# A change to a kernel

A Trainium2 kernel in Tile. Each change is traced through the code before it is run; then its result is given, and at the end why.

## The inputs

From the reference program:

~~~python
D_MODEL = 1024
BATCH = 1
SEQ = 512
DEPTH = 2
CHUNK = 64
N_MIXERS = 2
POOL_WINDOWS = (2, 4, 8, 16)
POOL_GROUPS = len(POOL_WINDOWS)
POOL_GW = D_MODEL // POOL_GROUPS
N_HEADS = 16
HEAD_DIM = D_MODEL // N_HEADS
LEFT_CHUNKS = 8
BAND_CHUNKS = LEFT_CHUNKS + 1
BAND = BAND_CHUNKS * CHUNK
REL_CLIP = 256
D_FF = 2816
CONV_W = 3
N_A = (DEPTH + 1) // 2
N_B = DEPTH // 2
EPS = 1e-6
kernel_name = "hybrid_pool_chunkattn_convffn"
_drawn_inputs = setup_inputs
def setup_inputs(seed: int = 0) -> dict:
    key = jax.random.key(seed)
    ks = jax.random.split(key, 16)
    f32 = jnp.float32
    D, F = D_MODEL, D_FF
    nrm = lambda k, shape, s: jax.random.normal(k, shape, f32) * s
    return {
        "x": nrm(ks[0], (BATCH, SEQ, D), 1.0),
        "mix_norm": 1.0 + nrm(ks[1], (DEPTH, D), 0.02),
        "ffn_norm": 1.0 + nrm(ks[2], (DEPTH, D), 0.02),
        "pool_w": nrm(ks[3], (N_A, POOL_GROUPS, POOL_GW, POOL_GW), POOL_GW ** -0.5),
        "pool_b": nrm(ks[4], (N_A, D), 0.02),
        "pool_scale": 1.0 + nrm(ks[5], (N_A, D), 0.1),
        "attn_wqkv": nrm(ks[6], (N_B, D, 3 * D), D ** -0.5),
        "attn_q_norm": 1.0 + nrm(ks[7], (N_B, HEAD_DIM), 0.02),
        "attn_k_norm": 1.0 + nrm(ks[8], (N_B, HEAD_DIM), 0.02),
        "attn_rel_bias": nrm(ks[9], (N_B, N_HEADS, 2 * REL_CLIP + 1), 0.1),
        "attn_wo": nrm(ks[10], (N_B, D, D), D ** -0.5),
        "ffn_w_gate": nrm(ks[11], (DEPTH, D, F), D ** -0.5),
        "ffn_w_val": nrm(ks[12], (DEPTH, D, F), D ** -0.5),
        "ffn_conv_w": nrm(ks[13], (DEPTH, CONV_W, F), CONV_W ** -0.5),
        "ffn_conv_b": nrm(ks[14], (DEPTH, F), 0.02),
        "ffn_w_out": nrm(ks[15], (DEPTH, F, D), F ** -0.5),
    }
def setup_inputs(seed=0):
    import zlib
    import numpy as np
    out = dict(_drawn_inputs(seed))
    spreads = {}
    factors = {'mix_norm': 3.529,
     'ffn_norm': 3.197,
     'pool_b': 2.811,
     'attn_q_norm': 8.0,
     'attn_k_norm': 8.0,
     'attn_rel_bias': 6.862,
     'ffn_conv_b': 4.829}
    for name, (base, spread) in spreads.items():
        noise = np.random.default_rng([zlib.crc32(name.encode()), seed]).standard_normal(out[name].shape)
        drawn = base * np.exp(spread * noise) if base else spread * noise
        out[name] = __import__('jax').numpy.asarray(drawn.astype(out[name].dtype))
    for name, factor in factors.items():
        out[name] = (out[name] * factor).astype(out[name].dtype)
    return out
~~~

## The kernel

This version passes the check below.

~~~python
from contextlib import ExitStack
import concourse.bass as bass
import concourse.tile as tile
from concourse import mybir
from concourse._compat import with_exitstack
from concourse.masks import make_identity
F32 = mybir.dt.float32
F32R = mybir.dt.float32r
AF = mybir.ActivationFunctionType
OP = mybir.AluOpType
PSUM = bass.MemoryType.PSUM
P = 128
S = 512
D = 1024
KD = D // P
F = 2816
NF = F // P
H = 16
HD = 64
NPAIR = H // 2
TT = S // P
WINDOWS = (2, 4, 8, 16)
PADW = 16
BANDW = P + PADW
EPS = 1e-6
CLIP = 256
RLEN = 639
NEG = -1e30
LAG = 2
BB = 2
AB = 3
HALF = S // 2
GROUPS = ((0, 6), (12, 5))
ONDVE = (1, 2, 3)
WARM = 24
BANKS = {"PQ": 2, "SS": 4}
C_MIXN = (0, 8)
C_FFNN = (16, 24)
C_PB, C_PS = 32, 40
C_CW = (48, 48 + 4 * NF)
C_QN = 48 + 8 * NF
C_KN = C_QN + 1
NCOL = C_KN + 1
@with_exitstack
def trunk(ctx: ExitStack, tc: tile.TileContext, xt, xT, cols, band, edge, poolw, gv, wout, wqk, wv, wo, rel, out):
    nc = tc.nc
    consts = ctx.enter_context(tc.tile_pool(name="consts", bufs=1))
    wp = ctx.enter_context(tc.tile_pool(name="wp", bufs=3))
    act = ctx.enter_context(tc.tile_pool(name="act", bufs=1))
    tmp = ctx.enter_context(tc.tile_pool(name="tmp", bufs=1))
    dram = ctx.enter_context(tc.tile_pool(name="dram", bufs=1, space=bass.MemoryType.DRAM))
    ps = ctx.enter_context(tc.tile_pool(name="ps", bufs=1, space=PSUM))
    X = [act.tile([P, S], F32, name=f"X{k}") for k in range(KD)]
    set1 = [act.tile([P, S], F32R, name=f"one{k}") for k in range(2 * KD)]
    set2 = [act.tile([P, S], F32R, name=f"two{k}") for k in range(2 * KD)]
    def psum(tag, name, bufs=2):
        return ps.tile([P, S], F32, name=name, tag=tag, bufs=bufs)
    def g_tile(name):
        return tmp.tile([P, S], F32, name=name, tag="g", bufs=6)
    def split(raw, hi, lo, eng=None):
        nc.scalar.activation(hi, raw, AF.Copy)
        (eng or nc.vector).tensor_sub(lo, raw, hi.bitcast(F32))
    def split_scaled(src, scale, hi, lo):
        nc.scalar.activation(hi, src, AF.Copy, scale=scale)
        nc.vector.scalar_tensor_tensor(lo, src, scale, hi.bitcast(F32), op0=OP.mult, op1=OP.subtract)
    def load_split(src, n, name, pool=None, eng=None):
        raw = wp.tile([P, 1024], F32, name=f"{name}_r", tag="wr")
        if pool:
            hi, lo = (pool.tile([P, n], F32R, name=f"{name}_{c}") for c in "hl")
        else:
            hi, lo = (wp.tile([P, 1024], F32R, name=f"{name}_{c}", tag=f"w{c}", bufs=2) for c in "hl")
        nc.sync.dma_start(raw[:, :n] if len(src.shape) == 2 else raw.rearrange("p (a b) -> p a b", a=src.shape[1]), src)
        split(raw[:, :n], hi[:, :n], lo[:, :n], eng)
        return hi, lo
    def mm3(o, sh, sl, mh, ml, first, last):
        yield nc.tensor.matmul(o, sh, mh, start=first, stop=False)
        yield nc.tensor.matmul(o, sh, ml, start=False, stop=False)
        yield nc.tensor.matmul(o, sl, mh, start=False, stop=last)
    def run(steps):
        for _ in steps:
            pass
    def rsqrt(a, y, t):
        nc.scalar.activation(t, a, AF.Ln)
        nc.scalar.activation(y, t, AF.Exp, scale=-0.5)
        nc.vector.scalar_tensor_tensor(t, y, -0.5, y, op0=OP.mult, op1=OP.mult)
        nc.vector.tensor_mul(t, t, a)
        nc.vector.scalar_tensor_tensor(y, t, 1.5, y, op0=OP.add, op1=OP.mult)
    def small(name, n, tag="nw"):
        return tmp.tile([P, n], F32, name=name, tag=f"{tag}{n}", bufs=4)
    def sumsq(k, acc, name):
        sq = g_tile(f"{name}_sq{k}") if k else acc
        nc.scalar.activation(sq, X[k], AF.Square)
        if k:
            nc.gpsimd.tensor_add(acc, acc, sq)
    def frame_rstd(acc, name):
        st = psum("P", f"{name}_st")
        for t in range(TT):
            nc.tensor.matmul(st[:, t:t + 1], acc[:, t * P:(t + 1) * P], ones, start=True, stop=True)
        a, y, t_ = (small(f"{name}_{c}", TT) for c in "ayt")
        nc.vector.tensor_scalar(a, st[:, :TT], 1.0 / D, EPS, op0=OP.mult, op1=OP.add)
        rsqrt(a, y, t_)
        return y
    def on_all(y, name):
        rb = psum("S", f"{name}_rb", 4)
        for t in range(TT):
            nc.tensor.transpose(rb[:, t * P:(t + 1) * P], y[:, t:t + 1].to_broadcast([P, P]), ident)
        R = big.tile([P, S], F32, name=f"{name}_R", tag="R")
        nc.vector.tensor_copy(R, rb)
        return R
    def acc_tile(name):
        return big.tile([P, S], F32, name=f"{name}_acc", tag="R")
    def first_weights(l, pool=None):
        return [load_split(gv[l, 0, i], 1024, f"gv{l}_0_{i}", pool, nc.gpsimd if i and l else None) for i in range(2)]
    with tc.tile_pool(name="start", bufs=1) as sp:
        nc.scalar.preload_act_table_set("natural_log_exp_and_others")
        XT = [sp.tile([P, D], F32, name=f"xt{t}") for t in range(TT)]
        for t in range(TT):
            nc.sync.dma_start(XT[t], xt[t])
        col = consts.tile([P, NCOL], F32, name="col")
        edg = consts.tile([PADW, 4, PADW], F32, name="edg")
        bd = sp.tile([P, 4, BANDW], F32, name="bd")
        nc.scalar.dma_start(bd, band)
        nc.scalar.dma_start(edg, edge)
        nc.scalar.dma_start(col, cols)
        ones = consts.tile([P, 1], F32, name="ones")
        nc.vector.memset(ones, 1.0)
        ident = consts.tile([P, P], F32, name="ident")
        make_identity(nc, ident)
        warm = psum("S", "warm", 4)
        for i in range(WARM):
            nc.tensor.matmul(warm[:, :P], ident, ident, start=True, stop=True)
        bdr = [sp.tile([P, S], F32R, name=f"bdr{g}") for g in range(4)]
        for g in range(4):
            nc.gpsimd.memset(bdr[g][:, :P].bitcast(F32), 0.0)
            nc.gpsimd.memset(bdr[g][:, P + BANDW:].bitcast(F32), 0.0)
        for g in range(4):
            nc.gpsimd.tensor_copy(bdr[g][:, P:P + BANDW], bd[:, g, :])
        h0 = sp.tile([PADW, D], F32, name="h0")
        rs0 = []
        for half in range(2):
            ss, a, y, t_ = (small(f"n0{half}_{c}", 2) for c in "sayt")
            junk = [sp.tile([P, D], mybir.dt.bfloat16, name=f"junk{half}_{c}", tag=f"junk{c}") for c in range(2)]
            t = 2 * half
            nc.scalar.activation(junk[0], XT[t], AF.Square, accum_out=ss[:, 0:1])
            nc.vector.tensor_tensor_reduce(out=junk[1], in0=XT[t + 1], in1=XT[t + 1], scale=1.0, scalar=0.0,
                                           op0=OP.mult, op1=OP.add, accum_out=ss[:, 1:2])
            nc.vector.tensor_scalar(a, ss, 1.0 / D, EPS, op0=OP.mult, op1=OP.add)
            rsqrt(a, y, t_)
            rs0.append(y)
        nc.gpsimd.tensor_mul(h0, XT[0][:PADW], rs0[0][:PADW, 0:1].to_broadcast([PADW, D]))
        for b in range(2):
            for t in range(TT):
                i = 2 * t + b
                split_scaled(XT[t][:, b * S:(b + 1) * S], rs0[t // 2][:, t % 2:t % 2 + 1], set2[i], set2[KD + i])
        pw = []
        for g in range(4):
            nc.sync.dma_start(X[2 * g], xT[:, 2 * g, :])
            nc.sync.dma_start(X[2 * g + 1], xT[:, 2 * g + 1, :])
            pw.append(load_split(poolw[:, g, :], 512, f"pw{g}", sp))
        first = first_weights(0)
        bs = consts.tile([P, KD], F32, name="bs")
        nc.gpsimd.tensor_mul(bs, col[:, C_PB:C_PB + KD], col[:, C_PS:C_PS + KD])
        for k in range(KD):
            nc.gpsimd.tensor_add(X[k], X[k], bs[:, k:k + 1].to_broadcast([P, S]))
        for k0 in (0, 4):
            o = {k: psum("S", f"y{k}", 4) if k0 else psum("PQ"[k % 2], f"y{k}") for k in range(k0, k0 + 4)}
            for u0, ts in ((0, (0, 1)), (2, (1, 2, 3))):
                for k in o:
                    f = slice(k % 4 * P, (k % 4 + 1) * P)
                    oc = o[k][:, u0 * P:(u0 + 2) * P]
                    for part in (0, KD):
                        for t in ts:
                            m = bdr[k // 2][:, (1 + u0 - t) * P:(3 + u0 - t) * P]
                            nc.tensor.matmul(oc, set2[part + 2 * t + k // 4][:, f], m, start=part + t == ts[0],
                                             stop=part > 0 and t == ts[-1] and u0 > 0)
                    if u0 == 0:
                        nc.tensor.matmul(o[k][:, :PADW], h0[:, k * P:(k + 1) * P], edg[:, k // 2, :], start=False, stop=True)
                    else:
                        split_scaled(o[k], col[:, C_MIXN[0] + k:C_MIXN[0] + k + 1], set1[k], set1[KD + k])
        for g in range(4):
            hi, lo = (w[:, :512].rearrange("p (c d) -> p c d", c=2) for w in pw[g])
            for j in range(2):
                k = 2 * g + j
                o = psum("PQ"[k % 2], f"po{k}")
                for c in range(2):
                    s = slice(j * P, (j + 1) * P)
                    run(mm3(o, hi[:, c, s], lo[:, c, s], set1[2 * g + c], set1[KD + 2 * g + c], c == 0, c == 1))
                nc.vector.scalar_tensor_tensor(X[k], o, col[:, C_PS + k:C_PS + k + 1], X[k], op0=OP.mult, op1=OP.add)
        rdram = dram.tile([H, RLEN], F32, name="rdram")
        rs = sp.tile([H, RLEN], F32, name="rs")
        nc.scalar.dma_start(rs[:, :384], rel[:, CLIP + 1 - P:])
        nc.gpsimd.tensor_scalar(rs[:, :384], rs[:, :384], -1.0, None, op0=OP.mult)
        nc.gpsimd.tensor_copy(rs[:, 384:], rs[:, 383:384].to_broadcast([H, RLEN - 384]))
        nc.gpsimd.dma_start(rdram, rs)
        gq = consts.tile([P, 2], F32, name="gq")
        nc.gpsimd.tensor_scalar(gq[:, 0:1], col[:, C_QN:C_QN + 1], -0.125, None, op0=OP.mult)
        nc.gpsimd.tensor_copy(gq[:, 1:2], col[:, C_KN:C_KN + 1])
    def prepare(XS, c, name):
        acc = acc_tile(name)
        for k in range(KD):
            split_scaled(X[k], col[:, c + k:c + k + 1], XS[k], XS[KD + k])
        for k in range(KD):
            sumsq(k, acc, name)
        return acc
    def ffn(l, first, pool):
        XS, free = (set1, set2) if l == 0 else (set2, set1)
        acc = prepare(XS, C_FFNN[l], f"f{l}")
        R = None
        def hidden(f):
            nonlocal R
            pgv = []
            for i in range(2):
                hi, lo = load_split(gv[l, f, i], 1024, f"gv{l}_{f}_{i}") if f else first[i]
                o = psum("PQ"[i], f"gv{l}_{f}_{i}")
                for k in range(KD):
                    s = slice(k * P, (k + 1) * P)
                    run(mm3(o, hi[:, s], lo[:, s], XS[k], XS[KD + k], k == 0, k == KD - 1))
                pgv.append(o)
            if f == 0:
                R = on_all(frame_rstd(acc, f"f{l}"), f"f{l}")
            pg, pv = pgv
            cw = [col[:, C_CW[l] + 4 * f + j:C_CW[l] + 4 * f + j + 1] for j in range(4)]
            a = pool.tile([P, 2 + S], F32, name=f"a{f}", tag="a", bufs=2)
            c = g_tile(f"c{f}")
            s_ = g_tile(f"s{f}")
            u = g_tile(f"u{f}")
            nc.gpsimd.memset(a[:, :2], 0.0)
            nc.vector.tensor_mul(a[:, 2:], pg, R)
            nc.scalar.activation(c, a[:, 2:], AF.Identity, scale=cw[2], bias=cw[3])
            nc.vector.scalar_tensor_tensor(c, a[:, 1:1 + S], cw[1], c, op0=OP.mult, op1=OP.add)
            nc.vector.scalar_tensor_tensor(c, a[:, 0:S], cw[0], c, op0=OP.mult, op1=OP.add)
            silu = nc.scalar.activation(s_, c, AF.Silu)
            if l == 0 and f == NF - 1:
                with tc.issue_after(silu.ins):
                    nc.scalar.preload_act_table_set("natural_log_exp_and_others")
            nc.gpsimd.tensor_mul(s_, s_, R)
            nc.vector.tensor_mul(u, pv, s_)
            return u
        slots = [free[:KD], free[KD:]]
        for c in range(2):
            old = [w[c][:, h * S:(h + 1) * S] for w in first for h in range(2)] if l else []
            slots[c] = slots[c] + [pool.tile([P, S], F32R, name=f"u{c}{j}") for j in range(21 - KD - len(old))] + old
        def forms(i, u0, u1):
            (b11, b12), (b21, b22) = ((u[:, :HALF], u[:, HALF:]) for u in (u0, u1))
            t12, t34 = g_tile(f"t12_{i}"), g_tile(f"t34_{i}")
            t1, t2, t3, t4 = t12[:, :HALF], t12[:, HALF:], t34[:, :HALF], t34[:, HALF:]
            nc.vector.tensor_sub(t1, b12, b11)
            nc.vector.tensor_sub(t2, b22, t1)
            nc.vector.tensor_sub(t3, b22, b12)
            nc.vector.tensor_sub(t4, b21, t2)
            where = {}
            for j, (raw, names) in enumerate(((u1, ("b21", "b22")), (t12, ("t1", "t2")), (t34, ("t3", "t4")))):
                hi, lo = (slots[c][3 * i + j] for c in range(2))
                split(raw, hi, lo)
                for q, name in enumerate(names):
                    where[name] = tuple(x[:, q * HALF:(q + 1) * HALF] for x in (hi, lo))
            fs = slice(i % 2 * HALF, (i % 2 + 1) * HALF)
            hi, lo = (slots[c][18 + i // 2][:, fs] for c in range(2))
            split(b11, hi, lo)
            where["b11"] = hi, lo
            return where
        def project(b, m, fm):
            n = m * P
            for dp in range(KD // 2):
                A = {}
                for j, ij in enumerate((3, 2, 0, 1)):
                    A[ij] = t = (wp.tile([P, 1024], F32, name=f"A{ij}", tag="wr") if j % 2 == 0 else
                                 pool.tile([P, 6 * P], F32, name=f"A{ij}", tag="ar", bufs=2))
                    nc.sync.dma_start(t[:, :n], wout[l, dp, :, (2 * b + ij * m) * P:(2 * b + (ij + 1) * m) * P])
                def total(eng, op, x, y, name):
                    t = pool.tile([P, 6 * P], F32, name=name, tag="as", bufs=AB)
                    eng.tensor_tensor(t[:, :n], x[:, :n], y[:, :n], op=op)
                    return t
                d0, d1 = X[2 * dp], X[2 * dp + 1]
                d00, d01, d10, d11 = d0[:, :HALF], d0[:, HALF:], d1[:, :HALF], d1[:, HALF:]
                banks = iter("PQSPQSS")
                def product(w, name):
                    if name in ("t2", "t1", "b22"):
                        hi, lo = (pool.tile([P, 6 * P], F32R, name=f"{name}_{c}", tag=f"b{c}", bufs=BB) for c in "hl")
                    else:
                        hi, lo = (wp.tile([P, 1024], F32R, name=f"{name}_{c}", tag=f"w{c}", bufs=2) for c in "hl")
                    split(w[:, :n], hi[:, :n], lo[:, :n])
                    tag = next(banks)
                    o = psum(tag, f"st_{name}", 4 if tag == "S" else 2)[:, :HALF]
                    for i in range(m):
                        s = slice(i * P, (i + 1) * P)
                        run(mm3(o, hi[:, s], lo[:, s], *fm[i][name], i == 0, i == m - 1))
                    return o
                def add(eng, into, o):
                    eng.tensor_add(into, into, o)
                s1 = total(nc.gpsimd, OP.add, A[2], A[3], "s1")
                s2 = total(nc.vector, OP.subtract, s1, A[0], "s2")
                s3 = total(nc.gpsimd, OP.subtract, A[0], A[2], "s3")
                p1 = product(A[0], "b11")
                add(nc.vector, d00, p1)
                p6 = product(s2, "t2")
                u23 = g_tile("u23")
                u2, u3 = u23[:, :HALF], u23[:, HALF:]
                nc.scalar.activation(u3, p1, AF.Copy)
                nc.vector.tensor_add(u2, u3, p6)
                add(nc.gpsimd, d01, u2)
                p7 = product(s3, "t3")
                nc.vector.tensor_add(u3, u2, p7)
                both = d1.rearrange("p (h t) -> p h t", h=2)
                nc.gpsimd.tensor_add(both, both, u3[:, None, :].to_broadcast([P, 2, HALF]))
                p5 = product(s1, "t1")
                add(nc.vector, d01, p5)
                add(nc.vector, d11, p5)
                s4 = total(nc.vector, OP.subtract, A[1], s2, "s4")
                add(nc.vector, d00, product(A[1], "b21"))
                add(nc.vector, d01, product(s4, "b22"))
                add(nc.vector, d10, product(A[3], "t4"))
                if l == 1 and b + 2 * m == NF:
                    for d in (2 * dp, 2 * dp + 1):
                        for fs in (slice(HALF, S), slice(0, HALF)):
                            nc.sync.dma_start(out[d * P:(d + 1) * P, fs], X[d][:, fs])
        for b, m in GROUPS:
            fm = []
            for i in range(m):
                u0 = hidden(b + i)
                u1 = hidden(b + m + i)
                fm.append(forms(i, u0, u1))
            project(b, m, fm)
    def attention():
        XS = set1
        acc = prepare(XS, C_MIXN[1], "n1")
        O2 = [big.tile([P, S], F32, name=f"o2_{p}") for p in range(NPAIR)]
        PT = [[[big.tile([P, 2, 2 * m + 2, P], F32R, name=f"pt{b}{m}{c}") for c in "hl"] for m in range(2)]
              for b in range(2)]
        for b in range(2):
            for m in range(2):
                for c in range(2):
                    nc.gpsimd.memset(PT[b][m][c][:, 0, 2 * m + 1, :].bitcast(F32), 0.0)
        V = {}
        def products(ov, w, name, at_six=None):
            for kk in range(4):
                hi, lo = load_split(w[kk], 1024, f"{name}_{kk}")
                for c in range(2):
                    k = 2 * kk + c
                    s = slice(c * S, (c + 1) * S)
                    for t in range(TT):
                        q = slice(t * P, (t + 1) * P)
                        yield from mm3(ov[t], XS[k][:, q], XS[KD + k][:, q], hi[:, s], lo[:, s], k == 0, k == KD - 1)
                if kk == 2 and at_six:
                    at_six()
        def project(c, banks="PQ"):
            nonlocal rcol
            ov = [psum(banks[t // 2], f"qk{c}_{t}", BANKS[banks]) for t in range(TT)]
            yield from products(ov, wqk[c], f"wqk{c}", (lambda: keep(range(4))) if c == 3 else None)
            if c == 0:
                rcol = frame_rstd(acc, "n1")
                nc.vector.scalar_tensor_tensor(r2, rcol, 1.0 / HD, rcol, op0=OP.mult, op1=OP.mult)
            ss, a, y, t_ = (small(f"qk{c}_{v}", 8 * TT) for v in "sayt")
            s3, a3, y3 = (v.rearrange("p (t h) -> p t h", t=TT) for v in (ss, a, y))
            for t in range(TT):
                Z[c, t] = z = big.tile([P, 8, HD], F32, name=f"z{c}_{t}", tag="z", bufs=4)
                sq = g_tile(f"zs{c}_{t}")
                nc.scalar.activation(sq, ov[t], AF.Square)
                nc.scalar.activation(z.rearrange("p h d -> p (h d)"), ov[t], AF.Copy)
                nc.vector.tensor_reduce(s3[:, t, :], sq.rearrange("p (h d) -> p h d", d=HD), axis=mybir.AxisListType.X, op=OP.add)
            nc.vector.tensor_mul(a3, s3, r2[:, :, None].to_broadcast([P, TT, 8]))
            nc.vector.tensor_scalar(a, a, EPS, None, op0=OP.add)
            rsqrt(a, y, t_)
            nc.vector.tensor_mul(y3, y3, rcol[:, :, None].to_broadcast([P, TT, 8]))
            for t in range(TT):
                nc.gpsimd.tensor_mul(Z[c, t], Z[c, t], y3[:, t, :, None].to_broadcast([P, 8, HD]))
        def values(half, banks):
            ov = [psum(banks[t // 2], f"v{half}_{t}", BANKS[banks]) for t in range(TT)]
            yield from products(ov, wv[half], f"wv{half}")
            for t in range(TT):
                for hh in range(2):
                    V[t, 2 * half + hh] = vt = set2[(t * 2 + half) * 2 + hh].rearrange("p (h a d) -> p h a d", h=4, a=2)
                    v4 = ov[t][:, hh * 256:(hh + 1) * 256].rearrange("p (h d) -> p h d", d=HD)
                    for e in range(2):
                        split_scaled(v4[:, e::2, :], rcol[:, t:t + 1], vt[:, e::2, e, :], vt[:, e::2, 1 - e, :])
        def output(ps_):
            p0, p1 = ps_[0], ps_[-1] + 1
            n = (p1 - p0) * P
            for d in range(KD):
                nd = D // n
                if d % nd == 0:
                    hi, lo = load_split(wo[d:d + nd, :, p0 * P:p1 * P].rearrange("d p m -> p d m"), D, f"wo{d}_{p0}")
                o = psum("PQ"[d % 2], f"wo{d}_{p0}")
                for p in ps_:
                    s = slice(d % nd * n + (p - p0) * P, d % nd * n + (p - p0 + 1) * P)
                    yield from mm3(o, hi[:, s], lo[:, s], XS[p], XS[KD + p], p == p0, p == p1 - 1)
                nc.vector.tensor_add(X[d], o, X[d])
        def keep(ps_):
            for p in ps_:
                split(O2[p], XS[p], XS[KD + p])
        def outputs():
            yield from output(range(4))
            keep((4, 5))
            yield from output((4, 5))
        def channel_major(p, i):
            zt = psum("S", f"zt{p}_{i}", 4)
            for t in range(TT):
                j = 4 * i + 2 * (p % 2)
                nc.tensor.transpose(zt[:, t * P:(t + 1) * P], Z[p // 2, t][:, j:j + 2, :].rearrange("p h d -> p (h d)"), ident)
            zh = big.tile([P, S], F32R, name=f"zh{p}_{i}", tag="zqk", bufs=8)
            zl = big.tile([P, S], F32R, name=f"zl{p}_{i}", tag="zqk", bufs=8)
            split_scaled(zt, gq[:, i:i + 1], zh, zl)
            QK[p, i] = zh, zl
        def scores(h, t):
            p, e = divmod(h, 2)
            (qh, ql), (kh, kl) = QK[p, 0], QK[p, 1]
            hs = slice(e * HD, (e + 1) * HD)
            if t == 0:
                BT[h] = B = big.tile([P, S], F32, name=f"B{h}", tag="B", bufs=2)
                base = rdram[h, :]
                nc.gpsimd.dma_start(B, bass.AP(tensor=base.tensor, offset=base.offset, ap=[[1, P], [1, S]]))
                nc.gpsimd.memset(B[:HD, :HD], -NEG)
            n = (t + 1) * P
            nw = max(n, 256)
            sc = psum("S", f"sc{h}_{t}", 4)
            run(mm3(sc[:, :nw], qh[hs, t * P:n], ql[hs, t * P:n], kh[hs, :nw], kl[hs, :nw], True, True))
            SM[h, t] = s_ = big.tile([P, S], F32, name=f"sb{h}_{t}", tag="sb", bufs=4)
            mx = tmp.tile([P, 3], F32, name=f"mx{h}_{t}", tag="mx", bufs=4)
            nc.vector.tensor_tensor_reduce(out=s_[:, :n], in0=sc[:, :n], in1=BT[h][:, :n][:, ::-1], scale=1.0,
                                           scalar=3e38, op0=OP.add, op1=OP.min, accum_out=mx[:, 0:1])
            nc.scalar.activation(s_[:, :n], s_[:, :n], AF.Exp, scale=-1.0, bias=mx[:, 0:1], accum_out=mx[:, 1:2])
            nc.vector.reciprocal(mx[:, 2:3], mx[:, 1:2])
            if t in ONDVE:
                nc.vector.tensor_scalar(s_[:, :n], s_[:, :n], mx[:, 2:3], None, op0=OP.mult)
            else:
                nc.scalar.activation(s_[:, :n], s_[:, :n], AF.Copy, scale=mx[:, 2:3])
        def turn(h, t):
            n = (t + 1) * P
            s_ = SM.pop((h, t))
            tp = psum("S", f"tp{h}_{t}", 4)
            for j in range(t + 1):
                nc.tensor.transpose(tp[:, j * P:(j + 1) * P], s_[:, j * P:(j + 1) * P], ident)
            ph, pl = (x[:, t % 2, :t + 1, :].rearrange("p j q -> p (j q)") for x in PT[h % 2][t // 2])
            split(tp[:, :n], ph, pl)
        def mix(h, m):
            p, e = divmod(h, 2)
            hs = slice(e * HD, (e + 1) * HD)
            fs = slice(256 * m, 256 * (m + 1))
            oo = psum("S", f"oo{h}_{m}", 4)
            for j in range(2 * m + 2):
                vv = V[j, h // 4][:, h % 4].rearrange("p a d -> p (a d)")
                for c in range(2):
                    nc.tensor.matmul(oo[:, :256], vv, PT[e][m][c][:, :, j, :],
                                     start=j == 0 and c == 0, stop=j == 2 * m + 1 and c == 1)
            ob = g_tile(f"ob{h}_{m}")
            other = slice(HD - e * HD, 2 * HD - e * HD)
            nc.scalar.activation(ob[hs, :256], oo[other, :256], AF.Copy)
            nc.vector.tensor_add(O2[p][hs, fs], oo[hs, :256], ob[hs, :256])
        Z, QK, BT, SM = {}, {}, {}, {}
        rcol, r2 = None, small("r2", TT)
        run(project(0, "SS"))
        run(values(0, "PQ"))
        for i in range(2):
            channel_major(0, i)
        run(values(1, "SS"))
        tiles_ = [(h, t) for h in range(H) for t in range(TT)]
        nb = len(tiles_)
        fillers = [(project(1), 96, -3, 8), (project(2), 96, 8, 24), (project(3), 96, 24, 40), (outputs(), 144, 40, nb + LAG + 6)]
        with tc.manual_schedule(engines={mybir.EngineType.PE}):
            cur, done = 0, 0
            def fill(upto):
                nonlocal cur, done
                while cur < len(fillers):
                    g, n, a, b = fillers[cur]
                    due = n * (upto - a) / (b - a)
                    while done < min(due, n):
                        next(g)
                        done += 1
                    if upto < b:
                        return
                    run(g)
                    cur, done = cur + 1, 0
            fill(0)
            for i in range(nb + LAG + 2):
                steps = []
                if i < nb:
                    steps.append(lambda: scores(*tiles_[i]))
                if i % 8 in (5, 6) and i + 3 < nb:
                    steps.append(lambda: channel_major(i // 8 + 1, i % 8 - 5))
                j = i - LAG
                if 0 <= j < nb:
                    steps.append(lambda: turn(*tiles_[j]))
                j2 = j - 1
                if 0 <= j2 < nb and j2 % 2:
                    steps.append(lambda: mix(tiles_[j2][0], tiles_[j2][1] // 2))
                for x, step in enumerate(steps):
                    step()
                    fill(i + (x + 1) / len(steps))
            fill(nb + LAG + 6)
        keep((6, 7))
        return output((6, 7))
    with tc.tile_pool(name="b0", bufs=1) as big:
        ffn(0, first, big)
    with tc.tile_pool(name="ba", bufs=1) as big:
        rest = attention()
    with tc.tile_pool(name="b1", bufs=1) as big:
        first = first_weights(1, big)
        run(rest)
        ffn(1, first, big)
def kernel(x, mix_norm, ffn_norm, pool_w, pool_b, pool_scale, attn_wqkv, attn_q_norm, attn_k_norm,
           attn_rel_bias, attn_wo, ffn_w_gate, ffn_w_val, ffn_conv_w, ffn_conv_b, ffn_w_out):
    import numpy as np
    import concourse.bacc as bacc
    from concourse.bass_utils import run_bass_kernel_spmd
    def tiles(v):
        return np.asarray(v).reshape(-1, P).T
    def chunks(w, ko, mo):
        w = np.asarray(w)
        kk, m = w.shape
        return w.reshape(kk // P, P, m // mo, mo).transpose(2, 1, 0, 3).reshape(m // mo, P, (kk // P) * mo)
    xt = np.asarray(x)[0].reshape(TT, P, D)
    lag = np.arange(P + PADW)[None, :] - np.arange(P)[:, None]
    band = np.stack([((lag >= 0) & (lag < w)) / w - (lag == 0) for w in WINDOWS], 1).astype(np.float32)
    i, j = np.arange(PADW)[:, None], np.arange(PADW)[None, :]
    edge = np.stack([np.where((i <= j) & (j < w - 1), 1.0 / (j + 1) - 1.0 / w, 0.0) for w in WINDOWS], 1).astype(np.float32)
    xT = np.asarray(x)[0].T.reshape(KD, P, S).transpose(1, 0, 2)
    cols = [tiles(mix_norm[0]), tiles(mix_norm[1]), tiles(ffn_norm[0]), tiles(ffn_norm[1]),
            tiles(pool_b[0]), tiles(pool_scale[0])]
    for l in range(2):
        per = [np.asarray(ffn_conv_w[l][j]).reshape(NF, P) for j in range(3)] + [np.asarray(ffn_conv_b[l]).reshape(NF, P)]
        cols.append(np.stack(per, 0).transpose(2, 1, 0).reshape(P, 4 * NF))
    cols += [np.concatenate([np.asarray(v[0])] * 2)[:, None] for v in (attn_q_norm, attn_k_norm)]
    poolw = np.asarray(pool_w)[0].reshape(4, 2, P, 256).transpose(2, 0, 1, 3).reshape(P, 4, 512)
    gv = np.stack([np.stack([chunks(ffn_w_gate[l], D, P), chunks(ffn_w_val[l], D, P)], 1) for l in range(2)])
    wout = np.asarray(ffn_w_out).reshape(2, NF, P, KD // 2, 2, P)
    wout = np.concatenate([wout[:, b:b + 2 * m].reshape(2, 2, m, P, KD // 2, 2, P).transpose(0, 4, 3, 5, 1, 2, 6)
                           .reshape(2, KD // 2, P, 4 * m * P) for b, m in GROUPS], 3)
    wqkv = np.asarray(attn_wqkv)[0]
    wqk = wqkv[:, :2 * D].reshape(4, 2, P, 2, 4, 256).transpose(4, 0, 2, 1, 3, 5).reshape(4, 4, P, 2 * S)
    wv = wqkv[:, 2 * D:].reshape(4, 2, P, 2, S).transpose(3, 0, 2, 1, 4).reshape(2, 4, P, 2 * S)
    wo = chunks(np.asarray(attn_wo)[0], D, P)
    rel = np.asarray(attn_rel_bias)[0]
    arrays = {"xt": xt, "xT": xT, "cols": np.concatenate(cols, 1), "band": band, "edge": edge, "poolw": poolw, "gv": gv, "wout": wout,
              "wqk": wqk, "wv": wv, "wo": wo, "rel": rel}
    arrays = {k: np.ascontiguousarray(v) for k, v in arrays.items()}
    nc = bacc.Bacc("TRN2", target_bir_lowering=False, num_devices=1)
    args = [nc.dram_tensor(k, v.shape, mybir.dt.from_np(v.dtype), kind="ExternalInput").ap() for k, v in arrays.items()]
    res = nc.dram_tensor("outT", (D, S), F32, kind="ExternalOutput").ap()
    with tile.TileContext(nc) as tc:
        trunk(tc, *args, res)
    r = run_bass_kernel_spmd(nc, [arrays], core_ids=[0])
    return np.ascontiguousarray(r.results[0]["outT"].T)[None]
~~~

## The check

Each version is built for the chip and then run in the instruction-level simulator with its race detector on. The run must end, and the outputs must be finite and agree with the reference within bounds. A version can fail by a data race, a semaphore race, a deadlock, NaN or inf, wrong values, a read of memory that it has not written, or a refusal by the build. The simulator fills memory that was never written with NaN and refuses most reads of bytes that still belong to an earlier tile. Tile gives a tile its slot at its first write; tiles of one tag take their slots in the order in which the code first writes them, while other ready work may be reordered; a deadlock over slots is found when the kernel is built.

## Change 1, to the kernel above

~~~diff
--- before.py
+++ after.py
@@ -27,11 +27,28 @@
 RLEN = 639
 NEG = -1e30
 LAG = 2
+LAGM = 1
 BB = 2
+FE = (7, 22, 38)
+FD = 0
+FO = LAG + 6
+CM = (5, 6)
+PQK = (1, 2, 3)
+PWO = (0, 4)
+PKEEP = (0, 1, 2, 3)
+HT = 0
+HS = 0
+HM = 0
+HZ = 0
+HP1 = 0
+HP2 = 0
+BF = ("t1", "b22", "t3")
+BN = ("t2", "t1", "b22")
+FIRST = (0,)
 AB = 3
 HALF = S // 2
 GROUPS = ((0, 6), (12, 5))
-ONDVE = (1, 2, 3)
+ONDVE = (2, 3)
 WARM = 24
 BANKS = {"PQ": 2, "SS": 4}
 C_MIXN = (0, 8)
@@ -70,7 +87,8 @@
         else:
             hi, lo = (wp.tile([P, 1024], F32R, name=f"{name}_{c}", tag=f"w{c}", bufs=2) for c in "hl")
         nc.sync.dma_start(raw[:, :n] if len(src.shape) == 2 else raw.rearrange("p (a b) -> p a b", a=src.shape[1]), src)
-        split(raw[:, :n], hi[:, :n], lo[:, :n], eng)
+        with tc.high_priority(offset=HP1):
+            split(raw[:, :n], hi[:, :n], lo[:, :n], eng)
         return hi, lo
     def mm3(o, sh, sl, mh, ml, first, last):
         yield nc.tensor.matmul(o, sh, mh, start=first, stop=False)
@@ -93,7 +111,7 @@
         if k:
             nc.gpsimd.tensor_add(acc, acc, sq)
     def frame_rstd(acc, name):
-        st = psum("P", f"{name}_st")
+        st = psum("S", f"{name}_st", 4)
         for t in range(TT):
             nc.tensor.matmul(st[:, t:t + 1], acc[:, t * P:(t + 1) * P], ones, start=True, stop=True)
         a, y, t_ = (small(f"{name}_{c}", TT) for c in "ayt")
@@ -107,8 +125,6 @@
         R = big.tile([P, S], F32, name=f"{name}_R", tag="R")
         nc.vector.tensor_copy(R, rb)
         return R
-    def acc_tile(name):
-        return big.tile([P, S], F32, name=f"{name}_acc", tag="R")
     def first_weights(l, pool=None):
         return [load_split(gv[l, 0, i], 1024, f"gv{l}_0_{i}", pool, nc.gpsimd if i and l else None) for i in range(2)]
     with tc.tile_pool(name="start", bufs=1) as sp:
@@ -181,7 +197,7 @@
             hi, lo = (w[:, :512].rearrange("p (c d) -> p c d", c=2) for w in pw[g])
             for j in range(2):
                 k = 2 * g + j
-                o = psum("PQ"[k % 2], f"po{k}")
+                o = psum("PQPQPQSS"[k], f"po{k}", 4 if k > 5 else 2)
                 for c in range(2):
                     s = slice(j * P, (j + 1) * P)
                     run(mm3(o, hi[:, c, s], lo[:, c, s], set1[2 * g + c], set1[KD + 2 * g + c], c == 0, c == 1))
@@ -196,7 +212,7 @@
         nc.gpsimd.tensor_scalar(gq[:, 0:1], col[:, C_QN:C_QN + 1], -0.125, None, op0=OP.mult)
         nc.gpsimd.tensor_copy(gq[:, 1:2], col[:, C_KN:C_KN + 1])
     def prepare(XS, c, name):
-        acc = acc_tile(name)
+        acc = g_tile(f"{name}_acc")
         for k in range(KD):
             split_scaled(X[k], col[:, c + k:c + k + 1], XS[k], XS[KD + k])
         for k in range(KD):
@@ -206,19 +222,28 @@
         XS, free = (set1, set2) if l == 0 else (set2, set1)
         acc = prepare(XS, C_FFNN[l], f"f{l}")
         R = None
-        def hidden(f):
-            nonlocal R
-            pgv = []
+        order = [f for b, m in GROUPS for i in range(m) for f in (b + i, b + m + i)]
+        chunks = [(f, i) for f in order for i in range(2)]
+        ready = dict(zip(chunks, first))
+        ends = [4 * GROUPS[0][1], len(chunks)]
+        def weights(n):
+            if n < len(chunks) and chunks[n] not in ready:
+                f, i = chunks[n]
+                ready[f, i] = load_split(gv[l, f, i], 1024, f"gv{l}_{f}_{i}")
+        def products(f, late=False):
             for i in range(2):
-                hi, lo = load_split(gv[l, f, i], 1024, f"gv{l}_{f}_{i}") if f else first[i]
-                o = psum("PQ"[i], f"gv{l}_{f}_{i}")
+                n = chunks.index((f, i))
+                weights(n)
+                hi, lo = ready.pop((f, i))
+                tag = "P" if i == 0 else "S" if late else "Q"
+                o = psum(tag, f"gv{l}_{f}_{i}", 4 if tag == "S" else 2)
                 for k in range(KD):
                     s = slice(k * P, (k + 1) * P)
                     run(mm3(o, hi[:, s], lo[:, s], XS[k], XS[KD + k], k == 0, k == KD - 1))
-                pgv.append(o)
-            if f == 0:
-                R = on_all(frame_rstd(acc, f"f{l}"), f"f{l}")
-            pg, pv = pgv
+                if n + 1 not in ends:
+                    weights(n + 1)
+                yield o
+        def hidden(f, pg, pv):
             cw = [col[:, C_CW[l] + 4 * f + j:C_CW[l] + 4 * f + j + 1] for j in range(4)]
             a = pool.tile([P, 2 + S], F32, name=f"a{f}", tag="a", bufs=2)
             c = g_tile(f"c{f}")
@@ -240,25 +265,26 @@
         for c in range(2):
             old = [w[c][:, h * S:(h + 1) * S] for w in first for h in range(2)] if l else []
             slots[c] = slots[c] + [pool.tile([P, S], F32R, name=f"u{c}{j}") for j in range(21 - KD - len(old))] + old
-        def forms(i, u0, u1):
-            (b11, b12), (b21, b22) = ((u[:, :HALF], u[:, HALF:]) for u in (u0, u1))
-            t12, t34 = g_tile(f"t12_{i}"), g_tile(f"t34_{i}")
-            t1, t2, t3, t4 = t12[:, :HALF], t12[:, HALF:], t34[:, :HALF], t34[:, HALF:]
+        def half(i, j):
+            return tuple(slots[c][18 + i // 2][:, (i % 2) * HALF:(i % 2 + 1) * HALF] if j is None else slots[c][3 * i + j // 2][:, j % 2 * HALF:(j % 2 + 1) * HALF] for c in range(2))
+        def forms(i, u0):
+            b11, b12 = u0[:, :HALF], u0[:, HALF:]
+            t1x, t23 = g_tile(f"t1_{i}"), g_tile(f"t23_{i}")
+            t1, t4, t2, t3 = t1x[:, :HALF], t1x[:, HALF:], t23[:, :HALF], t23[:, HALF:]
+            where = {"b11": half(i, None), "t1": half(i, 2), "t4": half(i, 3), "t2": half(i, 4), "t3": half(i, 5),
+                     "b21": half(i, 0), "b22": half(i, 1)}
             nc.vector.tensor_sub(t1, b12, b11)
+            split(b11, *where["b11"])
+            split(t1, *where["t1"])
+            u1 = yield
+            b21, b22 = u1[:, :HALF], u1[:, HALF:]
+            split(u1, *(slots[c][3 * i] for c in range(2)))
             nc.vector.tensor_sub(t2, b22, t1)
             nc.vector.tensor_sub(t3, b22, b12)
+            split(t23, *(slots[c][3 * i + 2] for c in range(2)))
             nc.vector.tensor_sub(t4, b21, t2)
-            where = {}
-            for j, (raw, names) in enumerate(((u1, ("b21", "b22")), (t12, ("t1", "t2")), (t34, ("t3", "t4")))):
-                hi, lo = (slots[c][3 * i + j] for c in range(2))
-                split(raw, hi, lo)
-                for q, name in enumerate(names):
-                    where[name] = tuple(x[:, q * HALF:(q + 1) * HALF] for x in (hi, lo))
-            fs = slice(i % 2 * HALF, (i % 2 + 1) * HALF)
-            hi, lo = (slots[c][18 + i // 2][:, fs] for c in range(2))
-            split(b11, hi, lo)
-            where["b11"] = hi, lo
-            return where
+            split(t4, *where["t4"])
+            yield where
         def project(b, m, fm):
             n = m * P
             for dp in range(KD // 2):
@@ -275,11 +301,12 @@
                 d00, d01, d10, d11 = d0[:, :HALF], d0[:, HALF:], d1[:, :HALF], d1[:, HALF:]
                 banks = iter("PQSPQSS")
                 def product(w, name):
-                    if name in ("t2", "t1", "b22"):
+                    if name in (BF if dp in FIRST else BN):
                         hi, lo = (pool.tile([P, 6 * P], F32R, name=f"{name}_{c}", tag=f"b{c}", bufs=BB) for c in "hl")
                     else:
                         hi, lo = (wp.tile([P, 1024], F32R, name=f"{name}_{c}", tag=f"w{c}", bufs=2) for c in "hl")
-                    split(w[:, :n], hi[:, :n], lo[:, :n])
+                    with tc.high_priority(offset=HP2):
+                        split(w[:, :n], hi[:, :n], lo[:, :n])
                     tag = next(banks)
                     o = psum(tag, f"st_{name}", 4 if tag == "S" else 2)[:, :HALF]
                     for i in range(m):
@@ -291,25 +318,34 @@
                 s1 = total(nc.gpsimd, OP.add, A[2], A[3], "s1")
                 s2 = total(nc.vector, OP.subtract, s1, A[0], "s2")
                 s3 = total(nc.gpsimd, OP.subtract, A[0], A[2], "s3")
-                p1 = product(A[0], "b11")
-                add(nc.vector, d00, p1)
-                p6 = product(s2, "t2")
+                s4 = total(nc.vector, OP.subtract, A[1], s2, "s4")
                 u23 = g_tile("u23")
                 u2, u3 = u23[:, :HALF], u23[:, HALF:]
-                nc.scalar.activation(u3, p1, AF.Copy)
-                nc.vector.tensor_add(u2, u3, p6)
-                add(nc.gpsimd, d01, u2)
-                p7 = product(s3, "t3")
-                nc.vector.tensor_add(u3, u2, p7)
                 both = d1.rearrange("p (h t) -> p h t", h=2)
-                nc.gpsimd.tensor_add(both, both, u3[:, None, :].to_broadcast([P, 2, HALF]))
-                p5 = product(s1, "t1")
-                add(nc.vector, d01, p5)
-                add(nc.vector, d11, p5)
-                s4 = total(nc.vector, OP.subtract, A[1], s2, "s4")
-                add(nc.vector, d00, product(A[1], "b21"))
-                add(nc.vector, d01, product(s4, "b22"))
-                add(nc.vector, d10, product(A[3], "t4"))
+                def p1():
+                    p1 = product(A[0], "b11")
+                    add(nc.vector, d00, p1)
+                    nc.scalar.activation(u3, p1, AF.Copy)
+                def p6():
+                    p6 = product(s2, "t2")
+                    nc.vector.tensor_add(u2, u3, p6)
+                    add(nc.gpsimd, d01, u2)
+                def p7():
+                    p7 = product(s3, "t3")
+                    nc.vector.tensor_add(u3, u2, p7)
+                    (nc.vector if dp == KD // 2 - 1 else nc.gpsimd).tensor_add(both, both, u3[:, None, :].to_broadcast([P, 2, HALF]))
+                def p5():
+                    p5 = product(s1, "t1")
+                    add(nc.vector, d01, p5)
+                    add(nc.vector, d11, p5)
+                def p2():
+                    add(nc.vector, d00, product(A[1], "b21"))
+                def p3():
+                    add(nc.vector, d01, product(s4, "b22"))
+                def p4():
+                    add(nc.vector, d10, product(A[3], "t4"))
+                for step in ((p1, p5, p2, p3, p6, p7, p4) if dp in FIRST else (p1, p6, p7, p5, p2, p3, p4)):
+                    step()
                 if l == 1 and b + 2 * m == NF:
                     for d in (2 * dp, 2 * dp + 1):
                         for fs in (slice(HALF, S), slice(0, HALF)):
@@ -317,9 +353,14 @@
         for b, m in GROUPS:
             fm = []
             for i in range(m):
-                u0 = hidden(b + i)
-                u1 = hidden(b + m + i)
-                fm.append(forms(i, u0, u1))
+                f0, f1 = b + i, b + m + i
+                p0 = list(products(f0))
+                if f0 == 0:
+                    R = on_all(frame_rstd(acc, f"f{l}"), f"f{l}")
+                u0 = hidden(f0, *p0)
+                fs = forms(i, u0)
+                next(fs)
+                fm.append(fs.send(hidden(f1, *products(f1, True))))
             project(b, m, fm)
     def attention():
         XS = set1
@@ -332,9 +373,9 @@
                 for c in range(2):
                     nc.gpsimd.memset(PT[b][m][c][:, 0, 2 * m + 1, :].bitcast(F32), 0.0)
         V = {}
-        def products(ov, w, name, at_six=None):
+        def products(ov, w, name, at_six=None, eng=None):
             for kk in range(4):
-                hi, lo = load_split(w[kk], 1024, f"{name}_{kk}")
+                hi, lo = load_split(w[kk], 1024, f"{name}_{kk}", eng=eng)
                 for c in range(2):
                     k = 2 * kk + c
                     s = slice(c * S, (c + 1) * S)
@@ -346,7 +387,7 @@
         def project(c, banks="PQ"):
             nonlocal rcol
             ov = [psum(banks[t // 2], f"qk{c}_{t}", BANKS[banks]) for t in range(TT)]
-            yield from products(ov, wqk[c], f"wqk{c}", (lambda: keep(range(4))) if c == 3 else None)
+            yield from products(ov, wqk[c], f"wqk{c}", (lambda: keep(range(4))) if c == 3 else None, nc.gpsimd if c in PQK else None)
             if c == 0:
                 rcol = frame_rstd(acc, "n1")
                 nc.vector.scalar_tensor_tensor(r2, rcol, 1.0 / HD, rcol, op0=OP.mult, op1=OP.mult)
@@ -379,7 +420,7 @@
             for d in range(KD):
                 nd = D // n
                 if d % nd == 0:
-                    hi, lo = load_split(wo[d:d + nd, :, p0 * P:p1 * P].rearrange("d p m -> p d m"), D, f"wo{d}_{p0}")
+                    hi, lo = load_split(wo[d:d + nd, :, p0 * P:p1 * P].rearrange("d p m -> p d m"), D, f"wo{d}_{p0}", eng=nc.gpsimd if p0 in PWO else None)
                 o = psum("PQ"[d % 2], f"wo{d}_{p0}")
                 for p in ps_:
                     s = slice(d % nd * n + (p - p0) * P, d % nd * n + (p - p0 + 1) * P)
@@ -387,7 +428,7 @@
                 nc.vector.tensor_add(X[d], o, X[d])
         def keep(ps_):
             for p in ps_:
-                split(O2[p], XS[p], XS[KD + p])
+                split(O2[p], XS[p], XS[KD + p], nc.gpsimd if p in PKEEP else None)
         def outputs():
             yield from output(range(4))
             keep((4, 5))
@@ -399,7 +440,8 @@
                 nc.tensor.transpose(zt[:, t * P:(t + 1) * P], Z[p // 2, t][:, j:j + 2, :].rearrange("p h d -> p (h d)"), ident)
             zh = big.tile([P, S], F32R, name=f"zh{p}_{i}", tag="zqk", bufs=8)
             zl = big.tile([P, S], F32R, name=f"zl{p}_{i}", tag="zqk", bufs=8)
-            split_scaled(zt, gq[:, i:i + 1], zh, zl)
+            with tc.high_priority(offset=HZ):
+                split_scaled(zt, gq[:, i:i + 1], zh, zl)
             QK[p, i] = zh, zl
         def scores(h, t):
             p, e = divmod(h, 2)
@@ -416,14 +458,15 @@
             run(mm3(sc[:, :nw], qh[hs, t * P:n], ql[hs, t * P:n], kh[hs, :nw], kl[hs, :nw], True, True))
             SM[h, t] = s_ = big.tile([P, S], F32, name=f"sb{h}_{t}", tag="sb", bufs=4)
             mx = tmp.tile([P, 3], F32, name=f"mx{h}_{t}", tag="mx", bufs=4)
-            nc.vector.tensor_tensor_reduce(out=s_[:, :n], in0=sc[:, :n], in1=BT[h][:, :n][:, ::-1], scale=1.0,
-                                           scalar=3e38, op0=OP.add, op1=OP.min, accum_out=mx[:, 0:1])
-            nc.scalar.activation(s_[:, :n], s_[:, :n], AF.Exp, scale=-1.0, bias=mx[:, 0:1], accum_out=mx[:, 1:2])
-            nc.vector.reciprocal(mx[:, 2:3], mx[:, 1:2])
-            if t in ONDVE:
-                nc.vector.tensor_scalar(s_[:, :n], s_[:, :n], mx[:, 2:3], None, op0=OP.mult)
-            else:
-                nc.scalar.activation(s_[:, :n], s_[:, :n], AF.Copy, scale=mx[:, 2:3])
+            with tc.high_priority(offset=HS):
+                nc.vector.tensor_tensor_reduce(out=s_[:, :n], in0=sc[:, :n], in1=BT[h][:, :n][:, ::-1], scale=1.0,
+                                               scalar=3e38, op0=OP.add, op1=OP.min, accum_out=mx[:, 0:1])
+                nc.scalar.activation(s_[:, :n], s_[:, :n], AF.Exp, scale=-1.0, bias=mx[:, 0:1], accum_out=mx[:, 1:2])
+                nc.vector.reciprocal(mx[:, 2:3], mx[:, 1:2])
+                if t in ONDVE:
+                    nc.vector.tensor_scalar(s_[:, :n], s_[:, :n], mx[:, 2:3], None, op0=OP.mult)
+                else:
+                    nc.scalar.activation(s_[:, :n], s_[:, :n], AF.Copy, scale=mx[:, 2:3])
         def turn(h, t):
             n = (t + 1) * P
             s_ = SM.pop((h, t))
@@ -431,7 +474,8 @@
             for j in range(t + 1):
                 nc.tensor.transpose(tp[:, j * P:(j + 1) * P], s_[:, j * P:(j + 1) * P], ident)
             ph, pl = (x[:, t % 2, :t + 1, :].rearrange("p j q -> p (j q)") for x in PT[h % 2][t // 2])
-            split(tp[:, :n], ph, pl)
+            with tc.high_priority(offset=HT):
+                split(tp[:, :n], ph, pl)
         def mix(h, m):
             p, e = divmod(h, 2)
             hs = slice(e * HD, (e + 1) * HD)
@@ -444,8 +488,9 @@
                                      start=j == 0 and c == 0, stop=j == 2 * m + 1 and c == 1)
             ob = g_tile(f"ob{h}_{m}")
             other = slice(HD - e * HD, 2 * HD - e * HD)
-            nc.scalar.activation(ob[hs, :256], oo[other, :256], AF.Copy)
-            nc.vector.tensor_add(O2[p][hs, fs], oo[hs, :256], ob[hs, :256])
+            with tc.high_priority(offset=HM):
+                nc.scalar.activation(ob[hs, :256], oo[other, :256], AF.Copy)
+                nc.vector.tensor_add(O2[p][hs, fs], oo[hs, :256], ob[hs, :256])
         Z, QK, BT, SM = {}, {}, {}, {}
         rcol, r2 = None, small("r2", TT)
         run(project(0, "SS"))
@@ -455,7 +500,7 @@
         run(values(1, "SS"))
         tiles_ = [(h, t) for h in range(H) for t in range(TT)]
         nb = len(tiles_)
-        fillers = [(project(1), 96, -3, 8), (project(2), 96, 8, 24), (project(3), 96, 24, 40), (outputs(), 144, 40, nb + LAG + 6)]
+        fillers = [(project(1), 96, -3, FE[0]), (project(2), 96, FE[0] + FD, FE[1]), (project(3), 96, FE[1] + FD, FE[2]), (outputs(), 144, FE[2] + FD, nb + FO)]
         with tc.manual_schedule(engines={mybir.EngineType.PE}):
             cur, done = 0, 0
             def fill(upto):
@@ -471,22 +516,22 @@
                     run(g)
                     cur, done = cur + 1, 0
             fill(0)
-            for i in range(nb + LAG + 2):
+            for i in range(nb + LAG + LAGM):
                 steps = []
                 if i < nb:
                     steps.append(lambda: scores(*tiles_[i]))
-                if i % 8 in (5, 6) and i + 3 < nb:
-                    steps.append(lambda: channel_major(i // 8 + 1, i % 8 - 5))
+                if i % 8 in CM and i + 3 < nb:
+                    steps.append(lambda: channel_major(i // 8 + 1, CM.index(i % 8)))
                 j = i - LAG
                 if 0 <= j < nb:
                     steps.append(lambda: turn(*tiles_[j]))
-                j2 = j - 1
+                j2 = j - LAGM
                 if 0 <= j2 < nb and j2 % 2:
                     steps.append(lambda: mix(tiles_[j2][0], tiles_[j2][1] // 2))
                 for x, step in enumerate(steps):
                     step()
                     fill(i + (x + 1) / len(steps))
-            fill(nb + LAG + 6)
+            fill(nb + FO)
         keep((6, 7))
         return output((6, 7))
     with tc.tile_pool(name="b0", bufs=1) as big:
@@ -536,7 +581,7 @@
     nc = bacc.Bacc("TRN2", target_bir_lowering=False, num_devices=1)
     args = [nc.dram_tensor(k, v.shape, mybir.dt.from_np(v.dtype), kind="ExternalInput").ap() for k, v in arrays.items()]
     res = nc.dram_tensor("outT", (D, S), F32, kind="ExternalOutput").ap()
-    with tile.TileContext(nc) as tc:
+    with tile.TileContext(nc, schedule_with_timeline_sim=True) as tc:
         trunk(tc, *args, res)
     r = run_bass_kernel_spmd(nc, [arrays], core_ids=[0])
     return np.ascontiguousarray(r.results[0]["outT"].T)[None]
~~~

### Trace

1. The hunks, in order.
- Constants: `LAGM`, `FE = (7, 22, 38)`, `FD`, `FO`, `CM`, engine lists, `BF`/`BN`/`FIRST`; the `H*` offsets are all 0. `ONDVE` loses 1.
- `load_split`, `product`, `channel_major`, `scores`, `turn`, `mix`: wrapped in `tc.high_priority(offset=0)`.
- `frame_rstd`: `st` moves from PSUM tag `P` to `S`. `po6` and `po7` move to `S`.
- `acc` moves from tag `R` to tag `g` (6 slots).
- `ffn`: weight prefetch through `weights`/`ready`; late value products in `S`; `forms` becomes a generator with a new slot layout; `project` has its steps reordered for `dp` 0.
- Attention: `eng=nc.gpsimd` for some splits; filler bounds go from 8/24/40 to `FE`; the loop length is `nb + LAG + LAGM`.
- `TileContext(..., schedule_with_timeline_sim=True)`.

2. `acc` in tag `g`. In `prepare`, `acc` is written by `Square(X0)`, then seven `sq` tiles follow. Can `sq6` starve while `acc` lives? `acc` plus sq1..sq5 fill six slots, and sq1 is free once `nc.gpsimd.tensor_add(acc, acc, sq)` has read it. Slots come from a pool of free ones, so `sq6` takes sq1's slot. Closed.

3. `st` in `S`. In attention, `project(0, "SS")` holds all four `S` banks in `ov` when `frame_rstd(acc, "n1")` asks for a fifth. `st` waits for `ov[0]`. Its readers are `nc.scalar.activation(sq, ov[t], AF.Square)` and the Copy into `z`; neither takes `rcol`, and `z` and `sq` have free slots (4 of `z`, 5 of `g`). This call precedes `tc.manual_schedule`, so those ready ScalarE instructions can go ahead of the waiting Ln. No cycle here. In `ffn`, `st` follows products in P and Q, so `S` can be had.

4. `ffn` prefetch. `chunks` has 4 entries per pair: 24 for m=6, 44 in all, and `ends = [24, 44]`. At n=0, `weights(1)` finds `(0, 1)` in `ready`. At n=1, chunk 2 is loaded after chunk 1's matmuls, into chunk 0's slot of `wh`/`wl`. At n=23 nothing is prefetched, so no `w` slot is held over `project`. At n=24 `weights(n)` loads. At n=43 nothing. Each `ready.pop` follows its load. Closed.

5. `forms`. For i=5, slots 15, 16, 17 and `18 + 5 // 2` = 20 of 21 are used. `t1` and `t4` go to the halves of slot 3i+1. `split(t23, ...)` writes slot 3i+2 with t2 first and t3 second, matching `half(i, 4)` and `half(i, 5)`. `t4` is written before its split and only that half is read. Live `g` tiles at the peak are u0, t1x, c, s, u1, t23: six. For l=1, slot 18 aliases `first[0]`; it is written by b11's split after `products(0)` consumed both first chunks. `R` is assigned before `hidden(0)` reads it. Closed.

6. `project` step order for `dp` 0: p1, p5, p2, p3, p6, p7, p4. `u3` is written by p1, `u2` is written by p6 from u3, and `u3` again by p7. `s4` is formed early from `s2`. With `bufs=AB` = 3 for tag `as`, does s4 wait? s1, s2, s3, s4 are four tiles, so s4 needs one released. At `dp` 0, s1 is released after the split of p5, p5 depends on none of s4, and p3 comes later. For the other `dp`, s2 must feed both s4 and p6; s3 feeds p7 and s1 feeds p5, none of which needs s4. The remaining question is the other rings in that order: with `BN`, t2 and t1 fill the two `b` slots and b22 takes t2's once p6 has multiplied. No cycle appears.

7. GpSimd operands. `split` with `nc.gpsimd` subtracts `raw` and `hi`, both in SBUF for the weights and for `O2`. The Trainium skill's PSUM page forbids GpSimd only PSUM operands. `add(nc.gpsimd, d01, u2)` reads SBUF also. Closed.

8. Filler bounds. Which filler tail falls where against the last read of its predecessor's `Z`? `Z` tiles are `tag="z", bufs=4`, four per `c`, so `Z[2, t]` needs slots of `Z[1, t]`. `channel_major(p, i)` reads `Z[p // 2, t]`, so p=2 and 3 read `Z[1]`. With `channel_major(i // 8 + 1, CM.index(i % 8))`, p=3 runs at i=21 (index 0) and i=22 (index 1).

For project(1), the end is 7: at i=6 there are four steps (scores, channel_major(1, 1), turn(4), mix for j2=3). `fill(7.0)` comes after all of them, so `Z[0]`'s last read is already emitted. That one holds.

9. For project(2), the end is `FE[1]` = 22. At i=21 there are three steps (j2=18 is even), and the last is `fill(22.0)`. `due` is 96·(22−7)/15 = 96, `upto < b` is false, and `run(g)` emits the tail. `nc.scalar.activation(z..., ov[t], AF.Copy)` for `Z[2, 0]` needs a `z` slot, all four of which hold `Z[1, 0..3]` until `channel_major(3, 1)` has transposed them at i=22. The Copy is on ScalarE, so that alone need not block TensorE. Does any TensorE instruction sit between?

10. At i=22 the steps are scores, channel_major(3, 1), turn(20), mix(j2=19). After scores, `fill(22.25)` runs project(3): `due` = 96·0.25/16 = 1.5, so `next(g)` is called twice, for two matmuls. The first writes `ov[0]`, `psum("P", "qk3_0", 2)`. Tag `P` has two slots, held by qk2_0 and qk2_1 (`banks[t // 2]` is P for t 0 and 1). qk2_0 is released only after its Square and its Copy into `Z[2, 0]`.

The chain is: the qk3_0 matmul waits for qk2_0's release; that needs the Copy; the Copy needs a slot of `Z[1, t]`; that needs the transposes of `channel_major(3, 1)`; and those are emitted on TensorE after the qk3_0 matmul.

11. Can TensorE pass the blocked matmul? The loop is inside `tc.manual_schedule(engines={mybir.EngineType.PE})`, which by its name and argument keeps the code's order on TensorE. The Trainium skill's TensorE page says MATMULs stay in program order and that the reorder is only the LDWEIGHTS pull-ahead; the transposes are matmuls there. So the cycle closes.

The old bound 24 put project(2)'s tail after i=22 and 23, past the last read, so its chain was open.

12. The third bound repeats it. `Z[2]` is last read by channel_major(5, 1) at i=38, project(3) ends at `fill(38.0)` in i=37, and `fill(38.25)` asks `outputs` for 144·0.25/34 = 1.06, so two matmuls into `wo0_0`, tag `P`, are emitted before that read.

The loop end is sound: nb + LAG + LAGM = 67 trips, and i=66 gives j2=63, the last mix.

13. Weighing. Steps 2 to 7 hold nothing that fails. Step 10 is a cycle over slots that does not depend on timing, only on the TensorE order being kept, and step 12 is a second one. The build should find it before any value is produced. The remaining doubt is how strictly the unseen `manual_schedule` holds the order. The forecast is a deadlock over the `z` and `P` slots at i=22.

Verdict before the run: it deadlocks (chance of passing: 10 in 100).

### Result

The version deadlocked.

~~~text
DeadlockException: Deadlock detected!
Tile B7_5337 (needed by I-5338, InstDMACopy from kernel.py::453) is waiting for a slot of tag 'B' of pool 'ba' (bufs=2); all of that tag's slots are held by B5_5049, B6_5222.
Tile z2_0_5118 (needed by I-5121, InstActivation from kernel.py::400) is waiting for a slot of tag 'z' of pool 'ba' (bufs=4); all of that tag's slots are held by z1_0_4617, z1_1_4622, z1_2_4627, z1_3_4632.
Tile qk3_0_5160 (needed by I-5170, InstMatmult from kernel.py::94) is waiting for a slot of tag 'P' of pool 'ps' (bufs=2); all of that tag's slots are held by qk2_0_4659, qk2_1_4660.
Tile wqk3_2_h_5413 (needed by I-5416, InstActivation from kernel.py::78) is waiting for a slot of tag 'wh' of pool 'wp' (bufs=2); all of that tag's slots are held by wqk3_0_h_5165, wqk3_1_h_5289.
Tile wo2_0_r_5863 (needed by I-5866, InstDMACopy from kernel.py::89) is waiting for a slot of tag 'wr' of pool 'wp' (bufs=3); all of that tag's slots are held by wo0_0_r_5704, wqk3_2_r_5412, wqk3_3_r_5544.
If the tiles on a line above must be live at the same time, raise bufs= for their tag or give some of them another tag.
  line 584, in kernel: with tile.TileContext(nc, schedule_with_timeline_sim=True) as tc:
~~~

## Trying a fix

Step 10 found this cycle: z2_0 waits on z1_0..z1_3, and qk3_0 on qk2_0 and qk2_1. `FE = (7, 22, 38)` set it off; step 12's bound 38 repeats it. Each tail must follow `channel_major(3, 1)` or `channel_major(5, 1)`, so bounds 23 and 39 suffice.

~~~diff
--- before.py
+++ after.py
@@ -30,5 +30,5 @@
 LAGM = 1
 BB = 2
-FE = (7, 22, 38)
+FE = (7, 23, 39)
 FD = 0
 FO = LAG + 6
~~~

Tails now follow all steps of i=22 and i=38, which frees `Z[1]` and `Z[2]`. Bounds 23 and 39 also place `keep(range(4))` correctly: `due` reaches 72 at 35.0, so matmul 73 and `keep` come at i=35, after `mix(7, 1)` at i=34. With 22 and 38, `keep` came before that mix and read unwritten `O2[3]`; moving `CM` alone would have left that. The remaining risk is the second ffn, which the deadlock may have hidden. Chance of passing: 86 in 100.

The patched version passed the check.

The run confirms the build and the values in the simulator; the patched version was not run on a chip. It cures the deadlock. The tails end one trip later than the change asked, but still before 24 and 40. "Each tail must follow" is stricter than the rule: what has to come after those transposes is the TensorE instruction that waits on the tail, here the next filler's first matmul. A later start of that filler through `FD`, or more `z` slots, could open the slot cycle too; more `z` slots alone would leave the early `keep` where it was.

## Why change 1 failed

A tile keeps its slot until its last access, and TensorE instructions under `tc.manual_schedule(engines={mybir.EngineType.PE})` keep their emitted order. The order is inferred from that call's name and argument, since its body is not printed; the deadlock bears both out. On such an engine, an instruction that waits for a slot must not be emitted ahead of an instruction that the slot's release needs, be it directly or, as here, through ScalarE's Copy into `Z[2, 0]`. The old bounds 24 and 40 protected these lines: each tail came after the last transposes of the previous `Z`.

On a chip. The build stops while the instructions are being ordered, so no program exists and nothing reaches a chip.

The trace in hindsight. The forecast was right. Steps 9 and 10 decided it, and the message prints both slot lines. Two side remarks are loose, without effect on the verdict. Step 5's six live `g` tiles is an overcount: t23 is first written from u1, and c and s have been read by the time u1 is written. Step 4's "into chunk 0's slot" holds for l=0 only, since `first_weights(1, big)` keeps the first two chunks of l=1 outside the `wh` and `wl` slots. The doubt in steps 11 and 13 over PE order is settled by the deadlock.

The trace missed a further fault of the same bounds, which no run showed: `at_six` is called at the 73rd `next` of `project(3)`. `fill(34.0)` gives 72 and `fill` at 34 1/3 gives at least 74, after `scores` but before `mix(7, 1)`, which writes the last part of `O2[3]`. `keep(range(4))` would thus come before that write in program order. The bounds of the passing kernel place the 72 at 36, after that `mix`; those of the patched version place it at 35, also after it.

To carry over. When the bounds that interleave generators into a manually ordered engine stream are moved, work out for each tag the trip of the predecessor's last access and check that each instruction on that engine that waits for the new owner, directly or through other engines, is emitted after that access, or that the tag has spare slots. Recount also every callback inside a generator against the writes that it reads.
